# A change to a kernel

A Trainium2 kernel in Tile. Each change is traced through the code before it is run; then its result is given, and at the end why.

## The reference

~~~python
import jax, jax.numpy as jnp
from jax import lax
import numpy as np
D_MODEL = 1024
BATCH = 1
SEQ = 1024
DEPTH = 1
GRID_W = 64
CTX_LEN = 256
D_MIX = D_MODEL
D_ATTN = D_MIX // 2
D_CONV = D_MIX - D_ATTN
HEAD_DIM = 64
N_HEADS = D_ATTN // HEAD_DIM
WIN_H = 8
WIN_W = 16
CONV_K = 3
ROPE_THETA = 10000.0
RMS_EPS = 1e-6
SPLIT_POINTS = (D_ATTN, 2 * D_ATTN, 3 * D_ATTN, 4 * D_ATTN,
                4 * D_ATTN + D_CONV, 4 * D_ATTN + 2 * D_CONV, 4 * D_ATTN + 3 * D_CONV)
D_IN = 4 * D_ATTN + 4 * D_CONV
kernel_name = "hybrid_natten_shortconv_dit_block"
def rmsnorm(x, g):
    xf = x.astype(jnp.float32)
    y = xf * lax.rsqrt(jnp.mean(xf * xf, axis=-1, keepdims=True) + RMS_EPS)
    return (y * g.astype(jnp.float32)).astype(x.dtype)
def adaln(cond, w_ada, b_ada):
    m = jax.nn.silu(cond) @ w_ada + b_ada
    return jnp.split(m, 3, axis=-1)
def heads(t):
    return t.reshape(*t.shape[:-1], N_HEADS, HEAD_DIM)
def axial_rope(t, n_cols):
    S = t.shape[1]
    nf = HEAD_DIM // 4
    inv = ROPE_THETA ** (-jnp.arange(nf, dtype=jnp.float32) / nf)
    pos = jnp.arange(S, dtype=jnp.int32)
    row = (pos // n_cols).astype(jnp.float32)
    col = (pos % n_cols).astype(jnp.float32)
    ang = jnp.stack([row[:, None] * inv, col[:, None] * inv], axis=1)
    cos = jnp.cos(ang)[:, None, :, None, :]
    sin = jnp.sin(ang)[:, None, :, None, :]
    tf = t.astype(jnp.float32).reshape(*t.shape[:-1], 2, 2, nf)
    rot = jnp.stack([-tf[..., 1, :], tf[..., 0, :]], axis=-2)
    return (tf * cos + rot * sin).reshape(t.shape).astype(t.dtype)
def neighbourhood_attention(q, k, v, kc, vc, rpb):
    Bn, S, H, Dh = q.shape
    rows = S // GRID_W
    wh = min(WIN_H, rows)
    scale = Dh ** -0.5
    q_plain = q.reshape(Bn, rows, GRID_W, H, Dh)
    q_rot = axial_rope(q, GRID_W).reshape(Bn, rows, GRID_W, H, Dh)
    k_rot = axial_rope(k, GRID_W).reshape(Bn, rows, GRID_W, H, Dh)
    v_g = v.reshape(Bn, rows, GRID_W, H, Dh)
    qi = jnp.arange(rows)
    row_start = jnp.clip(qi - wh // 2, 0, rows - wh)
    row_idx = row_start[:, None] + jnp.arange(wh)[None, :]
    k_rows = k_rot[:, row_idx]
    v_rows = v_g[:, row_idx]
    cols = jnp.arange(GRID_W)
    col_start = jnp.clip(cols - WIN_W // 2, 0, GRID_W - WIN_W)
    col_valid = (cols[None, :] >= col_start[:, None]) & (cols[None, :] < col_start[:, None] + WIN_W)
    dr = row_idx - qi[:, None] + (WIN_H - 1)
    dc = jnp.clip(cols[None, :] - cols[:, None] + (WIN_W - 1), 0, 2 * WIN_W - 2)
    bias = rpb[:, dr[:, None, :, None], dc[None, :, None, :]].astype(jnp.float32)
    s_lat = jnp.einsum('biqhd,birkhd->bhiqrk', q_rot, k_rows,
                       preferred_element_type=jnp.float32) * scale + bias
    s_lat = jnp.where(col_valid[:, None, :], s_lat, -jnp.inf)
    s_ctx = jnp.einsum('biqhd,blhd->bhiql', q_plain, kc,
                       preferred_element_type=jnp.float32) * scale
    n_lat = wh * GRID_W
    s = jnp.concatenate([s_lat.reshape(*s_lat.shape[:4], n_lat), s_ctx], axis=-1)
    p = jax.nn.softmax(s, axis=-1).astype(v.dtype)
    p_lat = p[..., :n_lat].reshape(s_lat.shape)
    p_ctx = p[..., n_lat:]
    o = (jnp.einsum('bhiqrk,birkhd->biqhd', p_lat, v_rows)
         + jnp.einsum('bhiql,blhd->biqhd', p_ctx, vc))
    return o.reshape(Bn, S, H * Dh)
def context_attention(qc, kc, vc):
    Bn, L, H, Dh = qc.shape
    s = jnp.einsum('blhd,bmhd->bhlm', qc, kc, preferred_element_type=jnp.float32) * (Dh ** -0.5)
    p = jax.nn.softmax(s, axis=-1).astype(vc.dtype)
    return jnp.einsum('bhlm,bmhd->blhd', p, vc).reshape(Bn, L, H * Dh)
def centred_short_conv(u, w, b):
    L = u.shape[1]
    pad = CONV_K // 2
    up = jnp.pad(u, ((0, 0), (pad, pad), (0, 0)))
    y = b
    for i in range(CONV_K):
        y = y + up[:, i:i + L] * w[i]
    return y
def gated_short_conv(u, bg, cg, zc, conv_w, conv_b):
    return bg * centred_short_conv(cg * u, conv_w, conv_b) * jax.nn.silu(zc)
def hybrid_layer(x, ctx, c, c_ctx, w_ada, b_ada, norm_g, w_in, q_norm_g, k_norm_g,
                 rpb, conv_w, conv_b, w_out, update_ctx):
    shift, scale, gate = adaln(c, w_ada, b_ada)
    shift_c, scale_c, gate_c = adaln(c_ctx, w_ada, b_ada)
    h = rmsnorm(x, norm_g) * (1 + scale[:, None]) + shift[:, None]
    hc = rmsnorm(ctx, norm_g) * (1 + scale_c) + shift_c
    q, k, v, za, u, bg, cg, zc = jnp.split(h @ w_in, SPLIT_POINTS, axis=-1)
    q = rmsnorm(heads(q), q_norm_g)
    k = rmsnorm(heads(k), k_norm_g)
    if update_ctx:
        qc, kc, vc, zac, uc, bgc, cgc, zcc = jnp.split(hc @ w_in, SPLIT_POINTS, axis=-1)
    else:
        kc, vc = jnp.split(hc @ w_in[:, D_ATTN:3 * D_ATTN], 2, axis=-1)
    kc = rmsnorm(heads(kc), k_norm_g)
    vc = heads(vc)
    attn = neighbourhood_attention(q, k, heads(v), kc, vc, rpb) * jax.nn.silu(za)
    conv = gated_short_conv(u, bg, cg, zc, conv_w, conv_b)
    x_new = x + gate[:, None] * (jnp.concatenate([attn, conv], axis=-1) @ w_out)
    if update_ctx:
        qc = rmsnorm(heads(qc), q_norm_g)
        attn_c = context_attention(qc, kc, vc) * jax.nn.silu(zac)
        conv_c = gated_short_conv(uc, bgc, cgc, zcc, conv_w, conv_b)
        ctx_new = ctx + gate_c * (jnp.concatenate([attn_c, conv_c], axis=-1) @ w_out)
    else:
        ctx_new = ctx
    return x_new, ctx_new
def setup_inputs(seed: int = 0) -> dict:
    key = jax.random.key(seed)
    ks = jax.random.split(key, 14)
    f32 = jnp.float32
    x = jax.random.normal(ks[0], (BATCH, SEQ, D_MODEL), f32)
    c = jax.random.normal(ks[1], (BATCH, D_MODEL), f32)
    ctx = jax.random.normal(ks[2], (BATCH, CTX_LEN, D_MODEL), f32)
    c_ctx = jax.random.normal(ks[3], (D_MODEL,), f32)
    w_ada = jax.random.normal(ks[4], (DEPTH, D_MODEL, 3 * D_MODEL), f32) * (0.5 * D_MODEL ** -0.5)
    b_ada = jax.random.normal(ks[5], (DEPTH, 3 * D_MODEL), f32) * 0.01
    norm_g = 1.0 + 0.1 * jax.random.normal(ks[6], (DEPTH, D_MODEL), f32)
    w_in = jax.random.normal(ks[7], (DEPTH, D_MODEL, D_IN), f32) * D_MODEL ** -0.5
    q_norm_g = 1.0 + 0.1 * jax.random.normal(ks[8], (DEPTH, HEAD_DIM), f32)
    k_norm_g = 1.0 + 0.1 * jax.random.normal(ks[9], (DEPTH, HEAD_DIM), f32)
    rpb = 0.1 * jax.random.normal(ks[10], (DEPTH, N_HEADS, 2 * WIN_H - 1, 2 * WIN_W - 1), f32)
    conv_w = jax.random.normal(ks[11], (DEPTH, CONV_K, D_CONV), f32) * CONV_K ** -0.5
    conv_b = 0.01 * jax.random.normal(ks[12], (DEPTH, D_CONV), f32)
    w_out = jax.random.normal(ks[13], (DEPTH, D_MIX, D_MODEL), f32) * D_MIX ** -0.5
    return {"x": x, "c": c, "ctx": ctx, "c_ctx": c_ctx, "w_ada": w_ada, "b_ada": b_ada,
            "norm_g": norm_g, "w_in": w_in, "q_norm_g": q_norm_g, "k_norm_g": k_norm_g,
            "rpb": rpb, "conv_w": conv_w, "conv_b": conv_b, "w_out": w_out}
def reference(x, c, ctx, c_ctx, w_ada, b_ada, norm_g, w_in, q_norm_g, k_norm_g,
              rpb, conv_w, conv_b, w_out):
    for l in range(DEPTH):
        x, ctx = hybrid_layer(x, ctx, c, c_ctx, w_ada[l], b_ada[l], norm_g[l], w_in[l],
                              q_norm_g[l], k_norm_g[l], rpb[l], conv_w[l], conv_b[l], w_out[l],
                              update_ctx=(l < DEPTH - 1))
    return x
_drawn_inputs = setup_inputs
def setup_inputs(seed=0):
    import zlib
    import numpy as np
    out = dict(_drawn_inputs(seed))
    spreads = {}
    factors = {'ctx': 6.223,
     'b_ada': 7.052,
     'q_norm_g': 8.0,
     'k_norm_g': 8.0,
     'rpb': 50.423,
     'conv_b': 36.693}
    for name, (base, spread) in spreads.items():
        noise = np.random.default_rng([zlib.crc32(name.encode()), seed]).standard_normal(out[name].shape)
        drawn = base * np.exp(spread * noise) if base else spread * noise
        out[name] = __import__('jax').numpy.asarray(drawn.astype(out[name].dtype))
    for name, factor in factors.items():
        out[name] = (out[name] * factor).astype(out[name].dtype)
    return out
~~~

## The kernel

This version passes the check below. Parts that the changes do not touch are left out, as marked.

~~~python
from contextlib import ExitStack
import numpy as np
import concourse.bacc as bacc
import concourse.bass as bass
import concourse.tile as tile
from concourse import mybir
from concourse.bass_utils import run_bass_kernel_spmd
F32 = mybir.dt.float32
F32R = mybir.dt.float32r
BF16 = mybir.dt.bfloat16
AF = mybir.ActivationFunctionType
ALU = mybir.AluOpType
# ... lines 13 to 15 left out
P = 128
D = 1024
T = 1024
L = 256
KT = D // P
GW, GH = 64, 16
NB = 8
NH, HD = 8, 64
NPAIR = NH // 2
NEG = -1.0e30
CTXT = 3
K_HALVES = [4, 5, 6, 0], [1, 2, 3, 7]
TICKS = [2, 3, 3, 4, 4, 4, 4, 1] + [4, 4, 4, 1] + [4, 4, 4, 2] + [4, 4, 4, 1] + 3 * [4, 4, 3, 1] + [3, 2, 3, 1]
# ... lines 29 to 37 stand in the diff
    "row5 sel5 fc041 ab5 u05 fc140 u15 fc042 hi05 fc141 hi15 lo05 pr6 ch6 lo15 sq8 cl6 q3 fc142 fc050 row6",
    "sq9 sel6 fc051 ab6 u06 fc150 root2 u16 fc052 hi06 fc151 hi16 lo06 pr7 lo16 fc152 ch7 row7 cl7 q4 fc060",
    "sel7 rg0 fc061 qh0 ab7 fc160 qh1 ql0 q5 fc062 qh2 u07 qh3 fc161 u17 hi07 Rt2 ql1 q6 fc162 hi17 lo07",
    "fc070 qh4 lo17 qh5 fc170 qh6 ql2 q7 e0 e1 e2 e3 fc071 qh7 ql3 fc171 R2 ql4 fc072 conv0 ql5 ql6 fc172",
# ... lines 42 to 44 left out
CQ, CK, CV, CZA, CU, CBG, CCG, CZC = (512 * i for i in range(8))
def body(tc, es, x, xb, xt, cb_, ct, w_mod, w_gate, b_ada, w_grp, w_col, q_g, k_g, bias, w_out, vecs, cst, out):
    nc = tc.nc
    strict = []
    class ordered:
        def __init__(self, engine):
            self.engine, self.last = engine, None
        def __getattr__(self, name):
            emit = getattr(self.engine, name)
            if self not in strict or name == "dma_start" and self is not sp:
                return emit
            def chained(*a, **kw):
                i = emit(*a, **kw)
                if self.last:
# ... lines 59 to 63 left out
    sp = ordered(nc.sync)
# ... lines 65 to 69 left out
    def mm3(ps, ah, al, bh, bl, first, last):
        i = pe.matmul(ps, ah, bh, start=first, stop=False)
        pe.matmul(ps, ah, bl, start=False, stop=False)
        pe.matmul(ps, al, bh, start=False, stop=last)
# ... lines 74 to 78 left out
    dr = es.enter_context(tc.tile_pool(name="dr", bufs=1, space=DRAM))
    def many(name, n, shape):
        return [dr.tile(shape, F32, name=f"{name}{i}")[:] for i in range(n)]
    o_d = many("o_d", NPAIR, [P, T])
    y_d = many("y_d", KT, [P, T])
    g_d = dr.tile([1, D], F32, name="g_d")
    rope_d = dr.tile([P, 2048], F32, name="rope_d")
    rs_d = many("rs_d", NPAIR, [2, 2, 512])
    z_d = many("z_d", NPAIR, [P, T])
    q_d = many("q_d", NPAIR, [P, 2, 4, 2, 256])
    k_d = many("k_d", NPAIR, [P, 4, 2, 256])
# ... lines 90 to 96 stand in the diff
    vec = cp.tile([P, P], F32, name="vec")
    nvec = vecs.shape[0]
# ... lines 99 to 105 stand in the diff
    oner = cp.tile([P, 64], F32R, name="oner")
    act.copy(oner[:, 0:1], few[:, 4:5])
    ones = oner[:, 0:1]
# ... lines 109 to 114 stand in the diff
    cw = vecT[:, 40:52]
    cb = vecT[:, 52:56]
    hs = ExitStack()
    hpool = hs.enter_context(sbuf("hpool", side="right"))
# ... lines 119 to 121 left out
    def more_h(ks):
        for k in ks:
            t = place(k, [P, 2, T], F32R, f"h{k}")
            hh.append(t[:, 0])
            hl.append(t[:, 1])
    cvp = hs.enter_context(sbuf("cvp", side="right"))
    bp = hs.enter_context(sbuf("bp", side="right"))
    b1 = bp.tile([P, KT], F32, name="b1")
    fill_up(bp, 192)
    hcs = es.enter_context(ExitStack())
    hcp = hcs.enter_context(sbuf("hcp"))
    hc = []
    def chunk_load(col, k):
        raw = wpp.tile([P, 3, P], F32, name="wr", tag="wr", bufs=5)
        sp.dma_start(raw[:].rearrange("p a n -> p (a n)"), w_grp[NPAIR if col == CU else (col - CQ) // P, k])
        return raw
    def chunk_split(raw):
        raw = raw[:].rearrange("p a b -> p (a b)")
# ... lines 140 to 165 left out
    def normed(qn, ps, scale, n):
        for h in range(n):
            cols = slice(h * HD, (h + 1) * HD)
            act.activation(qn[:, cols], ps[:, cols], AF.Identity, scale=scale[:, h:h + 1])
    stores = []
    def spill(dst, src):
        stores.append(lambda: sp.dma_start(dst, src.bitcast(F32)))
# ... lines 173 to 205 left out
    def ctx_products(ch):
        acc = [psm.tile([P, 512], F32, name="cacc", tag="U", bufs=2) for _ in range(2)]
        for k in range(KT):
            wh, _, both_ = ch[k]
# ... lines 210 to 220 left out
    def normed_ctx(pp, acc, scales):
        two, vs = [], next_vs()
# ... lines 223 to 239 left out
    def proj_tile(ch, t):
        ps = bank("pacc", "OOSS"[t % 4])
# ... lines 242 to 246 left out
        raws = []
# ... lines 248 to 269 left out
        for queue in chores:
# ... lines 271 to 288 left out
    def unit(col):
# ... lines 290 to 295 left out
        for half in range(2):
            cols = slice(half * 512, (half + 1) * 512)
            for k in range(KT):
                if k % 2 == 0:
                    yield None
                if k == 0:
# ... lines 302 to 304 left out
                    ps = psm.tile([P, 512], F32, name="pu", tag="U", bufs=2)
                if k % 2 == 0:
                    tick = 4 * half + k // 2
                    if nxt and tick == 0:
                        raws = unit_load(nxt)
# ... lines 310 to 313 left out
    def blocked(v):
        return v.rearrange("p (b r c) -> p b r c", b=2, r=16)
# ... lines 316 to 321 left out
    def conv_group(i, done=None):
# ... lines 323 to 329 left out
        def multiplied(half, ps):
            def product():
                dve.tensor_tensor(natural(cu[:, 1:T + 1], half), blocked(ps[:]), blocked(ub[half][:]), ALU.mult)
# ... lines 333 to 353 left out
        def taps(half, n):
            def middle():
                cvs.append(cvp.tile([P, 512], F32, name="cv", tag="cv", bufs=2))
# ... lines 357 to 370 left out
        def gains():
            for half, ps in sorted(done[CBG].items()) if done else ():
                chore(None, lambda half=half, ps=ps: times(half, ps, False), slow)
            for got in unit(CBG + i * P) if not done else ():
                if got:
                    half, ps = got
# ... lines 377 to 380 left out
        def gates():
            z, zs = [], []
# ... lines 383 to 390 left out
            for half in range(2):
                chore(None, lambda half=half: times(half, zs[half][:], done), slow)
            yield "stage"
        for part in (gains, gates) if done else (gates, gains):
            yield from part()
    held = []
    def silus(z):
        out = []
        for half, ps in z:
            out.append(cvp.tile([P, 512], F32, name="zs", tag="ub", bufs=2))
            act.activation(out[half], ps, AF.Silu)
        while held:
            for v in held.pop():
                act.activation(v, v, AF.Silu)
        return out
    def attn_group(f):
        def keep(half, ps):
            z = cvp.tile([P, 512], F32, name="z", tag="ub", bufs=2)
            act.copy(z, ps)
            sp.dma_start(z_d[f][:, half * 512:(half + 1) * 512], z)
        for got in unit(z_col(f)):
            if got:
# ... lines 413 to 420 stand in the diff
        pool.dma_start(ri_d[p].rearrange("h (x c) -> (h x) c", c=16), ri)
    def load_sums(f, half, rb, queue):
# ... lines 423 to 429 stand in the diff
    cxp = wps.enter_context(sbuf("cxp"))
    xs = ExitStack()
    xp = xs.enter_context(sbuf("xp"))
    sl = xs.enter_context(sbuf("sl", side="right"))
    pst = ExitStack()
    ps0 = pst.enter_context(psum("ps0"))
# ... lines 436 to 439 left out
    def load_x(t):
        if t < 4:
            if t % 2 == 0:
                pair.append(place(6 + t // 2, [P, 2, D], F32, "xn"))
            xn[t] = pair[t // 2][:, t % 2]
        else:
            xn[t] = xp.tile([P, D], F32, name="xn", tag="xn", bufs=4)[:]
        sp.dma_start(xn[t], xb[t * P:(t + 1) * P] if t < NB else cb_[(t - NB) * P:(t - NB + 1) * P])
# ... lines 448 to 456 left out
    acc0 = [{}, {}, {}]
    for u, half in (0, 0), (2, 0), (0, 1), (2, 1), (1, 0), (1, 1):
        acc0[u][half] = ps0.tile([P, 512], F32, name=f"acc{u}{half}", tag=f"acc{u}{half}")
# ... lines 460 to 474 left out
    def products(k):
        mods[k] = tr()
        for kt in range(KT):
            g = 32 * (kt % 4)
            pe.matmul(mods[k][g:g + 32, :2 * P], c32[:, kt], slabs[k][:, kt], start=kt < 4, stop=kt >= 4, skip_group_check=True)
    def row_copy(k):
        rows[k] = cvp.tile([P, 2 * P], F32, name="rw", tag="ub", bufs=2)
        act.copy(rows[k], mods[k][:, :2 * P])
# ... lines 483 to 485 left out
    def modulation(k):
        a = ab[:, k].rearrange("p (w j) -> p j w", w=2)
        dve.tensor_scalar(a[:, 1], mods[k][:, 2:4], b1[:, k:k + 1], ng[:, k:k + 1], ALU.add, ALU.mult)
        dve.tensor_scalar(a[:, 0], mods[k][:, 0:2], bsh[:, k:k + 1], None, ALU.add)
    scaled = {}
    def scale(key, src, r, k, w):
        odd = key[1] if w else key[0]
        hw = bmp.tile([P, 3 * 384 if odd % 2 else 512], F32, name="hw", tag=("kc_s", "bt")[odd % 2], bufs=2)
        scaled[key] = hw[:, :src.shape[1]]
# ... lines 495 to 502 stand in the diff
        dve.tensor_tensor(v, early(k), spread_r[0], ALU.mult)
        scaled["v", k] = v[:]
    def scale_early(k):
        hw = bmp.tile([P, 3 * 384], F32, name="hw", tag="bt", bufs=2)
        scaled[0, k] = hw[:, :512]
        dve.tensor_scalar(scaled[0, k], scaled["v", k], ab[:, k, 1:2], ab[:, k, 0:1], ALU.mult, ALU.add)
    def shift_high(key, hi, k, w):
        if ("v", k) in scaled and key == (0, k):
            act.activation(hi, scaled["v", k], AF.Identity, bias=ab[:, k, 0:1], scale=ab[:, k, 1:2])
            return
        act.activation(hi, scaled[key], AF.Identity, bias=ab[:, k, 2 * w:2 * w + 1])
    def shift_low(key, lo, hi, k, w):
        if ("v", k) in scaled and key == (0, k):
            scaled.pop(("v", k))
            dve.tensor_tensor(lo, scaled.pop(key), hi.bitcast(F32), ALU.subtract)
            return
        dve.scalar_tensor_tensor(lo, scaled.pop(key), ab[:, k, 2 * w:2 * w + 1], hi.bitcast(F32), ALU.add, ALU.subtract)
# ... lines 520 to 527 left out
    def cast_chunk(raws, k):
        raw = raws[k][:].rearrange("p a b -> p (a b)")
        w = wpp.tile([P, 2, 384], F32R, name="w", tag="w", bufs=12)
        act.copy(w[:, 0], raw)
        raws[k] = raw, w
    def rest_of_chunk(raws, k):
        raw, w = raws[k]
        dve.tensor_tensor(w[:, 1], raw, w[:, 0].bitcast(F32), ALU.subtract)
        raws[k] = w[:, 0], w[:, 1], w[:, :, P:384]
# ... lines 537 to 544 left out
    gkc1 = cp.tile([P, 1, HD], F32, name="gkc")
    gkc = gkc1[:]
    tables = []
    def gains(i):
        rw, gqk = tables[0]
        if i == 0:
            pool.tensor_scalar(gqk[:, 0], gqk[:, 0], 0.125, None, ALU.mult)
            pool.tensor_tensor(gkc1[:, 0], gqk[:, 0], gqk[:, 1], ALU.mult)
            tables.append(sl.tile([P, 2, NB, 2, HD], F32, name="rg", tag="slab", bufs=3))
        n, k = divmod(i, 2)
        rraw = rw[:, 512 * n:512 * n + 512].rearrange("p (b d) -> p b d", d=HD)
        dve.tensor_tensor(tables[1][:, n, :, k], rraw, gqk[:, k:k + 1].broadcast_to([P, NB, HD]), ALU.mult)
        if i == 3:
            sp.dma_start(rope_d, tables[1][:].rearrange("p n b k d -> p (n b k d)"))
    def context_high(k):
        if k % 4 == 0:
            hc.append(hcp.tile([P, KT // 2, 2, L], F32R, name="hc", tag="AB"[k // 4]))
        scale(("c", k), xc[k // 2][:, k % 2], spread_r[2][:, :L], k, 1)
        shift_high(("c", k), hc[k // 4][:, k % 4, 0], k, 1)
    def context_low(k):
# ... lines 565 to 573 stand in the diff
        "c": lambda k: chunks.update({k: chunk_load(CU, k)}), "q": lambda k: ch.update({k: chunk_load(CQ, k)}),
        "e": lambda k: load_ct(k), "g": lambda i: tables.append(gains_load()),
        "sq": lambda t: square(t), "root": lambda g: root(g),
        "Rt": lambda g: copies.update({g: spread_rows(g)}), "R": lambda g: copies[g](),
        "pr": lambda k: products(k), "row": lambda k: row_copy(k), "sel": lambda k: selected(k), "ab": lambda k: modulation(k),
# ... lines 579 to 585 stand in the diff
        "warm": keep_clock, "Hi": lambda k: context_high(k), "Lo": lambda k: context_low(k),
        "conv": lambda i: conv_step(),
    }
    def do(steps):
# ... lines 590 to 596 stand in the diff
        next(group0[0])
        do_acts()
        do_dves()
    group0 = []
    more_h(range(6))
    do(LOADS)
    keep_clock(6)
# ... lines 604 to 606 left out
    act.activation(c2[:].rearrange("p k a -> p a k"), vecT[:, 0:16].rearrange("p (a k) -> p a k", a=2), AF.Silu)
    dve.tensor_scalar(b1, bsc, 1.0, None, ALU.add)
    onef = cp.tile([P, 32], F32, name="onef")
    pool.memset(onef, 1.0)
    c32 = cvp.tile([P, KT, 32], F32, name="c32", tag="cv", bufs=2)
    pool.memset(c32, 0.0)
    act.copy(c32[:, :, 0:2], c2)
    keep_clock(14)
# ... lines 615 to 626 left out
    def bank(name, tag):
        return (pss if tag == "S" else psm).tile([P, 512], F32, name=name, tag=tag, bufs=2)
    uw = hs.enter_context(sbuf("uw", side="right"))
    class gate_row:
# ... lines 631 to 635 left out
        def load(self, kt):
            at, tag = ((bmp, "kc_s"), (uw, "uraw"))[kt % 2]
# ... lines 638 to 640 left out
        def add(self, kt):
            for nh, w in enumerate(self.w.pop(kt)):
                ga = self.acc[:, nh * 512:(nh + 1) * 512]
                dve.scalar_tensor_tensor(ga, w, c2[:, kt, 0:1], ga, ALU.mult, ALU.add)
        def split(self):
            self.parts = []
            for nh, tag in enumerate(("cv", "ub")):
                two = [cvp.tile([P, 512], F32R, name="gp", tag=tag, bufs=2) for _ in range(2)]
                halves(*two, self.acc[:, nh * 512:(nh + 1) * 512])
                self.parts.append(two)
        def sum(self):
            for nh in range(2):
                ps = psm.tile([P, 512], F32, name="pgate", tag="U", bufs=2)
# ... lines 654 to 660 left out
        for step, size in list(rows.ap)[1:]:
# ... lines 662 to 665 left out
    def seen(v, j, cols=None):
        lo, hi = cols or span(j)
        return v.rearrange("p (c r) -> p c r", r=16)[:, lo:hi, 5 * (j % 2):12 + 4 * (j % 2)]
    def twelve(v, j):
        lo, hi = span(j)
        return v.rearrange("p (c r) -> p c r", r=16)[:, lo:hi, 4 * (j % 2):12 + 4 * (j % 2)]
    def cells(v, j, cols=None):
        at = span(j)
        lo, hi = cols or at
        return v[:, (lo - at[0]) * 12:(hi - at[0]) * 12].rearrange("p (c r) -> p c r", r=12)[:, :, j % 2:]
    class head:
# ... lines 677 to 688 left out
            self.kc = bmp.tile([P, 2, L], F32R, name="kc_s", tag="kc_s", bufs=2)
# ... lines 690 to 697 left out
        def masks(self):
            self.bt = bmp.tile([P, 3, 384], F32, name="bt", tag="bt", bufs=2)
# ... lines 700 to 763 left out
    def both(v, n, part=slice(0, 31)):
        lo, hi = span(2 * (n % 4))
        return v[:, :, part.start * 12:min(part.stop, hi - lo) * 12]
    def maxima_of(n):
        lo, hi = span(2 * (n % 4))
# ... lines 769 to 773 left out
    def maxima(e):
        blocks = turned(e) if e < 4 * NH else []
# ... lines 776 to 783 left out
        def back():
            for i in range(nb):
                pe.transpose(pm[:, 256 + i * P:256 + (i + 1) * P], rm[:, i:i + 1].broadcast_to([P, P]), ident)
            v, step = mg[:, blocks[0] * P:], (blocks[-1] - blocks[0]) * P or P
# ... lines 788 to 790 left out
    def weighted(hd_):
# ... lines 792 to 801 left out
        last = len(sides[0]) - 1
        for k in range(last + 1):
            for side in sides:
                j, dst, src = side[k]
                pe.matmul(dst, hd_.v[:, j], src, start=k == 0, stop=k == last, skip_group_check=True)
    def quarter(n):
# ... lines 808 to 810 left out
        left = do_frees(1) + 2 if n > 2 else 3
# ... lines 812 to 834 left out
        def biased():
            sb = sbs[n] = sb_new()
            bt = now[0][1].bt[:].rearrange("p v n -> p (v n)")[:, :1128].rearrange("p (a n) -> p a n", a=2)
# ... lines 838 to 848 left out
        for _ in range(n > 0):
# ... lines 850 to 867 left out
        for _ in range(ticks - (n > 0)):
# ... lines 869 to 874 left out
    def fillers():
        for unit_ in (attn_group(0), conv_group(1), attn_group(1), conv_group(2), attn_group(2), attn_group(3), conv_group(3)):
            for got in unit_:
                if got is None:
                    yield
# ... lines 880 to 882 left out
    follows.update(zip(units, units[1:]))
    fill = fillers()
    pps = ExitStack()
    pp = pps.enter_context(sbuf("ppn"))
    sq = pp.tile([P, 4, HD + 1], F32, name="sq")
    vss += [pp.tile([P, 2, 2, HD], F32, name=f"vs{i}")[:] for i in range(3)]
    pool.memset(sq[:, :, HD:], EPS)
    rope = pp.tile([P, 2, NB, 2, HD], F32, name="rope")
    sp.dma_start(rope[:].rearrange("p a b k d -> p (a b k d)"), rope_d)
# ... lines 892 to 942 stand in the diff
            loaded[z_col(0)] = unit_load(z_col(0))
        if 1 <= n <= KT:
            gate.load(n - 1)
        if n == NT - 3:
            act.activation(few[:, 5:6], ones, AF.Exp)
        if n == NT - 6:
            heads[0].masks()
            heads[0].load_k()
# ... lines 951 to 964 stand in the diff
            next(fill)
        if n < NT:
            tiles[n] = proj_tile(ch, t)
            if n == 0:
                do(CONTEXT)
        else:
            for _ in range((4, 3, 1)[n - NT]):
                next(fill)
        if 5 <= n < 9:
            for _ in range(2):
                next(group0)
        if n == 9:
            for _ in group0:
                pass
        if 0 < n <= NT:
# ... lines 980 to 983 left out
            if n % 2 == 0:
                q, r = divmod(n - 1, NB)
                spill_v(q, r - 1, vs)
        if t == at + 1 and n < NT:
            ctx_sums(pp, cacc)
            cscales = [head_scale(pp, a, 2) for a in cacc]
        if 1 < n <= NT + 1:
            m, r = n - 2, (n - 2) % NB
            qn = rms_normed(pp, tiles[m], scales.pop(m))
        while waiting:
            waiting.pop(0)()
        if 4 <= t and p + 1 < NPAIR:
            nxt.append(chunk_split(raws.pop(0)))
        if 1 < n <= NT + 1:
            tiles[m] = rotated(pp, rope, qn, r)
# ... lines 999 to 1006 stand in the diff
        if n == KT + 3:
            gate.split()
        if n == KT + 5:
            gate.sum()
        if t == at and n < NT:
            cacc = ctx_products(ch)
        if n % 2 == 0 and n >= 4:
            waiting.append(turn_qk(pp, (n - 4) // NB, [tiles.pop(n - 4), tiles.pop(n - 3)], (n - 4) % NB))
        if t == at + 3 and n < NT:
            waiting.append(turn_kc(pp, p, *kc))
    while waiting:
        waiting.pop(0)()
    flush()
# ... lines 1020 to 1041 stand in the diff
        sp.dma_start(ri, rs_d[f].rearrange("h b (x c) -> (h b x) c", c=16))
        cols = [slice(half * 512, (half + 1) * 512) for half in range(2)]
        zs = [ap.tile([P, 512], F32, name="zs", tag="zs", bufs=2) for _ in cols]
        for v, c in zip(zs, cols):
            sp.dma_start(v, z_d[f][:, c])
        yield
        dve.reciprocal(ri, ri)
        sp.dma_start(ri_d[f].rearrange("h (x c) -> (h x) c", c=16), ri)
        held.append(zs)
        chore(lambda: silus(()))
        yield
        while held:
            yield
        for v, c in zip(zs, cols):
            tb, rb = (ap.tile([P, 512], F32, name=n, tag=n, bufs=1) for n in ("tb", "rb"))
            half = cols.index(c)
            sp.dma_start(tb, o_d[f][:, c])
            load_sums(f, half, rb, sp)
            yield
            dve.tensor_tensor(v, v, rb, ALU.mult)
            dve.tensor_tensor(tb, tb, v, ALU.mult)
            sp.dma_start(y_d[f][:, c], tb)
            yield
    with sbuf("att") as ap, psum("psb") as psb:
        sbank = psb.tile([P, 2, 512], F32, name="pss")
        strict[:] = every
        mx = ap.tile([P, T], F32, name="mx")
        sb_new = lambda: ap.tile([P, 2, 384], F32, name="sb", tag="sb", bufs=8)
        mg = ap.tile([P, T], F32, name="mg")
        heads[0].load_v()
        for n in range(len(TICKS)):
            h, g = divmod(n, 4)
            if 0 < h < NH and g == 1:
                heads[h].load_v()
            if h + 1 < NH and g:
# ... lines 1077 to 1161 stand in the diff
            for c in tiles_:
                (ah, al), (bh, bl) = left[q, i], right[q, i]
                at = slice(c * P, (c + 1) * P)
                for n, (v, w) in enumerate(((ah, bh), (ah, bl), (al, bh))):
# ... lines 1166 to 1234 stand in the diff
        add(c2_[c], c, m11[c])
# ... lines 1236 to 1251 stand in the diff
        put(m22[c], 4 + c, 1)
    head_, tail = slice(0, 384), slice(384, 512)
    for c in range(3):
# ... lines 1255 to 1267 stand in the diff
    nf = HD // 4
    inv = np.power(10000.0, -np.arange(nf, dtype=np.float64) / nf).astype(np.float32)
    at = np.arange(NB)[None, :, None]
    row = ((p // 16)[:, None, None] + 8 * (at % 2)).astype(np.float32)
    col = ((p % 16)[:, None, None] + 16 * (at // 2)).astype(np.float32)
# ... lines 1273 to 1277 left out
    parts = [np.eye(P), comb, cos, sin]
    return np.concatenate([a.reshape(P, -1).astype(np.float32) for a in parts], axis=1)
# ... lines 1280 to 1292 left out
def kernel(**inputs):
# ... lines 1294 to 1300 left out
    cols = [[CQ + p * P, CK + p * P, CV + p * P] for p in range(NPAIR)] + [[CU, CBG, CCG]]
# ... lines 1302 to 1316 left out
~~~

## The check

Each version is built for the chip and then run in the instruction-level simulator with its race detector on. The run must end, and the outputs must be finite and agree with the reference within bounds. A version can fail by a data race, a semaphore race, a deadlock, NaN or inf, wrong values, a read of memory that it has not written, or a refusal by the build. The simulator fills memory that was never written with NaN and refuses most reads of bytes that still belong to an earlier tile. Tile gives a tile its slot at its first write; tiles of one tag take their slots in the order in which the code first writes them, while other ready work may be reordered; a deadlock over slots is found when the kernel is built. The race detector takes semaphore waits and drains, with what follows from them, as order. Queue order serves between TensorE's matmuls and transposes, except in the row-tile case below; on another engine it does not order a compute instruction's write after an earlier compute instruction's read, whatever the distance. It also counts as data races, when nothing orders them, two engines on one PSUM bank and 32-partition quadrant, reads included; two matmuls from different row tiles of one tiling mode into one bank and quadrant; and two Pool instructions in which different Q7 cores both read or both write the same 16 partitions, the cores being counted from each operand's start partition. A wait on an engine's compute instruction covers its earlier compute instructions. Most reads of SBUF or PSUM bytes last written under another tensor's name are refused, padding included.

## Change 1, to the kernel above

~~~diff
--- before.py
+++ after.py
@@ -29,9 +29,9 @@
 EPS = 1e-6
 LOADS = "x0 x1 x2 x3 s0 c0 s1 c1 x4 x5 x6 x7 t10 t11 s2 t02 t12 c2"
 STEPS = [
-    "sq0 T000 sq1 T010 sq2 T001 sq3 T011 more root0 warm4 Rt0 pr0 s3 t03 t13 c3 R0 ch0 v00 v01 row0 cl0 sel0",
+    "sq0 T0 sq1 T1 sq2 warm2 T2 sq3 warm4 T3 more root0 warm8 Rt0 pr0 s3 t03 t13 c3 R0 ch0 v00 v01 row0 cl0 sel0",
     "warm5 ab0 pr1 s4 u00 hi00 ch1 lo00 fc000 row1 cl1 sel1 sq4 fc001 ab1 u01 fc002 hi01 sq5 lo01 fc010 fc011",
-    "sq6 fc012 sq7 root1 Rt1 R1 u10 t04 pr2 u11 t14 c4 s5 hi10 hi11 fc100 lo10 row2 lo11 fc101 ch2 sel2 cl2",
+    "sq6 fc012 sq7 root1 fill10 Rt1 R1 u10 t04 pr2 u11 t14 c4 s5 hi10 hi11 fc100 lo10 row2 lo11 fc101 ch2 sel2 cl2",
     "fc102 ab2 u02 t05 fc110 pr3 u12 t15 c5 s6 hi02 hi12 lo02 fc111 row3 lo12 fc020 ch3 fc112 cl3 sel3 fc021",
     "ab3 u03 t06 fc120 u13 t16 c6 n0 n1 fc022 hi03 fc121 hi13 lo03 pr4 s7 lo13 ch4 fc122 cl4 row4 sel4 fc030",
     "ab4 u04 t07 fc130 u14 t17 c7 fc031 hi04 fc131 hi14 lo04 fc032 lo14 ch5 fc132 cl5 pr5 g0 q0 q1 q2 fc040",
@@ -90,7 +90,7 @@
     v_d = many("v_d", NPAIR, [P, 2, NB + 2, HD])
     kc_d = many("kc_d", NPAIR, [P, 2, L])
     ri_d = many("ri_d", NPAIR, [2, T])
-    w_d = many("w_d", 4, [P, 5, 2, 512])
+    w_d = many("w_d", 4, [P, 2, D])
     cp = es.enter_context(sbuf("cp"))
     ci = cp.tile([P, P + 2], F32, name="ci")
     ident = ci[:, 0:P]
@@ -99,7 +99,6 @@
     sp.dma_start(vec[:nvec], vecs)
     sp.dma_start(ci, cst[:, 0:P + 2])
     few = cp.tile([P, 8], F32, name="few")
-    gcol = cp.tile([P, KT], F32, name="gcol")
     pool.memset(few[:, 0:4], -0.5)
     pool.memset(few[:, 4:5], 1.0)
     mhalf = few[:, 0:4]
@@ -109,6 +108,8 @@
     vecT = es.enter_context(sbuf("vp", side="right")).tile([P, nvec], F32, name="vecT")
     def fill_up(pool_, n):
         pool_.tile([P, n // 4], F32, name="pad")
+    zeros = cp.tile([P, P], BF16, name="zeros")
+    pool.memset(zeros, 0.0)
     c2 = cp.tile([P, KT, 2], F32, name="c2")
     ab = cp.tile([P, KT, 4], F32, name="ab")
     ng, bsh, bsc = vecT[:, 16:24], vecT[:, 24:32], vecT[:, 32:40]
@@ -413,8 +414,7 @@
                 chore(lambda got=got: keep(*got))
             else:
                 yield
-    def recip(p, pl):
-        ri = pl.tile([P, 16], F32, name="ri")
+    def recip(p, ri):
         pool.dma_start(ri, rs_d[p].rearrange("h b (x c) -> (h b x) c", c=16))
         yield
         dve.reciprocal(ri, ri)
@@ -423,7 +423,7 @@
         for i in range(2):
             queue.dma_start(rb[64 * i:64 * i + 64],
                             ri_d[f][i:i + 1, half * 512:(half + 1) * 512].broadcast_to([64, 512]))
-    prs = ExitStack()
+    prs = es.enter_context(ExitStack())
     bmp = prs.enter_context(sbuf("bmp"))
     wps = ExitStack()
     wpp = wps.enter_context(sbuf("wpp"))
@@ -495,8 +495,8 @@
         dve.scalar_tensor_tensor(scaled[key], src, ab[:, k, 2 * w + 1:2 * w + 2], r, ALU.mult, ALU.mult)
     def early(k):
         return acc0[(0, 2)[k]][1]
-    def transposed(k, i):
-        for t in (2 * i, 2 * i + 1):
+    def transposed(t):
+        for k in range(2):
             pe.transpose(early(k)[:, t * P:(t + 1) * P], xn[t][:, k * P:(k + 1) * P], ident)
     def normed_early(k):
         v = bmp.tile([P, 512], F32, name="hw", tag="kc_s", bufs=2)
@@ -565,9 +565,11 @@
         shift_low(("c", k), hc[k // 4][:, k % 4, 1], hc[k // 4][:, k % 4, 0], k, 1)
     warm = cvp.tile([P, 512], BF16, name="warm", tag="ub", bufs=2)
     pool.memset(warm, 0.0)
-    def keep_clock(n):
+    def keep_clock(n, late=False):
+        v = zeros[:].rearrange("p (o n) -> p o n", o=1).broadcast_to([P, 4, P]) if late else warm
+        ps = acc0[1][1][:].rearrange("p (a n) -> p a n", a=4) if late else acc0[1][1]
         for _ in range(n):
-            pe.matmul(acc0[1][1], warm[:, :P], warm, start=True, stop=True)
+            pe.matmul(ps, zeros if late else warm[:, :P], v, start=True, stop=True)
     copies = {}
     does = {
         "x": lambda t: load_x(t), "n": lambda t: load_x(NB + t), "t": lambda h, k: load_t(h, k), "s": lambda k: load_slab(k),
@@ -579,7 +581,7 @@
         "ch": lambda k: cast_chunk(chunks, k), "cl": lambda k: rest_of_chunk(chunks, k),
         "qh": lambda k: cast_chunk(ch, k), "ql": lambda k: rest_of_chunk(ch, k),
         "u": lambda h, k: scale((h, k), xh[h, k][:], spread_r[h][:], k, 0) if (h, k) in xh else scale_early(k),
-        "T": lambda h, k, i: transposed(k, i), "v": lambda h, k: normed_early(k), "more": lambda: more_h(range(6, KT)),
+        "T": lambda t: transposed(t), "fill": lambda n: keep_clock(n, True), "v": lambda h, k: normed_early(k), "more": lambda: more_h(range(6, KT)),
         "hi": lambda h, k: shift_high((h, k), half_of(hh[k], h), k, 0),
         "lo": lambda h, k: shift_low((h, k), half_of(hl[k], h), half_of(hh[k], h), k, 0),
         "fc": lambda h, k, i: first_columns(h, k, i), "rg": lambda i: gains(i),
@@ -590,7 +592,7 @@
         for word in steps.split():
             name = word.rstrip("0123456789")
             at = word[len(name):]
-            does[name](*([int(at)] if name == "warm" else map(int, at)))
+            does[name](*([int(at)] if name in ("warm", "fill") else map(int, at)))
     def conv_step():
         if not group0:
             group0.append(conv_group(0, {u: acc0[n] for n, u in enumerate((CU, CBG, CCG))}))
@@ -892,51 +894,29 @@
     gate = gate_row()
     tiles, scales, waiting, nxt, raws = {}, {}, [], [], []
     NT = NPAIR * NB
-    wsum, high, low = [], {}, {}
+    wsum = []
     def load_blocks(i):
         for fs in K_HALVES:
-            wsum.append(bmp.tile([P, 3 * 384], F32R, name="ws", tag="bt", bufs=2)[:, :D])
-            sp.dma_start(wsum[-1].bitcast(F32), w_out[0, fs[i] * P:(fs[i] + 1) * P])
-    def piece(tag):
-        return uw.tile([P, 4, P], F32R, name="wp", tag=tag, bufs=4)[:].rearrange("p a b -> p (a b)")
+            wsum.append(bmp.tile([P, 3 * 384], F32, name="ws", tag="bt", bufs=2)[:, :D])
+            sp.dma_start(wsum[-1], w_out[0, fs[i] * P:(fs[i] + 1) * P])
     def add_blocks(i, step):
-        (a11, a21), (a12, a22) = blocks = [[v[:, :512], v[:, 512:]] for v in wsum]
-        (b11, b21), (b12, b22) = [[v.bitcast(F32) for v in two] for two in blocks]
-        def high_of(q, v, tag):
-            high[q] = piece(tag)
-            act.copy(high[q], v)
-        def low_of(q, v, dst):
-            dve.tensor_tensor(dst, v, high[q].bitcast(F32), ALU.subtract)
-            low[q] = dst
-        if step == 0:
-            high_of(0, b11, "uh")
-            dve.tensor_tensor(b22, b21, b22, ALU.add)
-            dve.tensor_tensor(b21, b11, b21, ALU.subtract)
-        if step == 1:
-            low_of(0, b11, piece("ul"))
-            dve.tensor_tensor(b11, b22, b11, ALU.subtract)
-            dve.tensor_tensor(b12, b12, b11, ALU.subtract)
-            high_of(1, b22, "uh")
-            high_of(4, b21, "uh")
+        (a11, a21), (a12, a22) = ([v[:, :512], v[:, 512:]] for v in wsum)
         if step == 2:
-            high_of(2, b11, "ul")
-            high_of(3, b12, "ul")
-            low_of(1, b22, a22)
-            low_of(4, b21, a21)
-            low_of(2, b11, a11)
-            low_of(3, b12, a12)
-            for q in range(5):
-                spill(w_d[i][:, q, 0], high.pop(q))
-                spill(w_d[i][:, q, 1], low.pop(q))
-            wsum.clear()
+            dve.tensor_tensor(a22, a21, a22, ALU.add)
+            dve.tensor_tensor(a21, a11, a21, ALU.subtract)
+        if step == 3:
+            dve.tensor_tensor(a11, a22, a11, ALU.subtract)
+            dve.tensor_tensor(a12, a12, a11, ALU.subtract)
+            for k in range(2):
+                spill(w_d[i][:, k], wsum.pop(0))
     def flush():
         while stores:
             stores.pop(0)()
     for n in range(NT + 3):
         p, t = divmod(n, NB)
         at = 2 if p < NPAIR - 1 else 0
-        if 1 <= t and p + 1 < NPAIR:
-            raws += [chunk_load(CQ + (p + 1) * P, k) for k in ([t - 1] if t < NB - 1 else [t - 1, t])]
+        if t and p + 1 < NPAIR:
+            raws.append(chunk_load(CQ + (p + 1) * P, t))
         if n == 0:
             loaded[z_col(4)] = unit_load(z_col(4))
         if n == NT - 8:
@@ -951,14 +931,16 @@
         if n == NT - 5:
             heads[0].load_q()
         flush()
-        blocks = divmod(n - 9, 4)
-        if 9 <= n < 25 and blocks[1] == 0:
+        blocks = divmod(n - 6, 5)
+        if 6 <= n < 26 and blocks[1] == 0:
             load_blocks(blocks[0])
         if n == 16:
-            sp.dma_start(gcol, g_d.rearrange("o (t p) -> p (o t)", p=P))
+            sp.dma_start(ab[:, :, 0], g_d.rearrange("o (t p) -> p (o t)", p=P))
         if t == 0 and 0 < n < NT:
             nxt += map(chunk_split, raws)
             ch, nxt, raws = nxt, [], []
+        if t == 0 and p + 1 < NPAIR:
+            raws.append(chunk_load(CQ + (p + 1) * P, 0))
         if n == 0:
             next(group0)
         if n == NT - 4:
@@ -999,8 +981,8 @@
         if t == at + 2 and n < NT:
             kc = normed_ctx(pp, cacc, cscales)
         do_dves()
-        if 9 <= n < 25 and blocks[1]:
-            add_blocks(blocks[0], blocks[1] - 1)
+        if 6 <= n < 26 and blocks[1] in (2, 3):
+            add_blocks(*blocks)
         if 2 <= n < KT + 2:
             gate.add(n - 2)
         do_acts()
@@ -1020,22 +1002,36 @@
     pps.close()
     wps.close()
     s_banks.close()
-    vs_ = ExitStack()
+    vs_ = es.enter_context(ExitStack())
     prp = vs_.enter_context(sbuf("prp"))
-    vts = [prp.tile([P, NB + 2, HD], F32, name=f"v{i}") for i in range(2)]
-    left = {}
-    def left_tile(q, i, pl, tag):
-        if tag in "AB":
-            if i % 2 == 0:
-                left[q] = pl.tile([P, 2, 2, 512], F32R, name="left", tag="AB"[i // 2])
-            return left[q][:, i % 2]
-        return pl.tile([P, 2, 512], F32R, name="left", tag="left", bufs=6)[:]
-    def load_left(q, pl, tag, queue, steps=range(4)):
-        for i in steps:
-            two = left_tile(q, i, pl, tag)
-            queue.dma_start(two.bitcast(F32).rearrange("p l c -> p (l c)"),
-                            w_d[i][:, {1: 0, 5: 1, 6: 2, 3: 3, 7: 4}[q]].rearrange("p l c -> p (l c)"))
-            left[q, i] = two[:, 0], two[:, 1]
+    vts = [prp.tile([P, NB + 2, HD], F32, name=f"v{i}", tag=f"v{i}") for i in range(2)]
+    ri_last = prp.tile([P, 64], F32, name="ri")
+    left_raw, raw_y = {}, {}
+    def left_rows(q, i):
+        if q in (1, 2, 4):
+            f = K_HALVES[q != 1][i]
+            return w_out[0, f * P:(f + 1) * P, 512 * (q == 4):512 * (q == 4) + 512]
+        k, c = {6: (0, 0), 7: (0, 1), 3: (1, 0), 5: (1, 1)}[q]
+        return w_d[i][:, k, c * 512:c * 512 + 512]
+    def load_left(q, tag):
+        left_raw[q] = hcp.tile([P, 4, 512], F32, name="wraw", tag=tag)
+        for i in range(4):
+            sp.dma_start(left_raw[q][:, i], left_rows(q, i))
+    def load_y(v, f, queue=None):
+        (queue or sp).dma_start(v, y_d[f])
+        raw_y[f] = v.rearrange("p (a n) -> p a n", a=2)
+    def early_loads(n):
+        if n in (30, 31):
+            load_left(*((1, "A"), (5, "B"))[n - 30])
+        if n == 32:
+            for f in (4, 5):
+                load_y(bmp.tile([P, 3 * 384], F32, name="y", tag="bt", bufs=2)[:, :T], f)
+        if n in (33, 34):
+            two = prp.tile([P, 2, T], F32, name="y", tag="AB"[n - 33])
+            load_y(two[:, 0], (6, 1)[n - 33])
+            if n == 33:
+                load_y(two[:, 1], 0)
+            return two[:, 1]
     gating = []
     def gated(f):
         ri = ap.tile([P, 16], F32, name="ri", tag="ri", bufs=4)
@@ -1077,85 +1073,56 @@
                 nx = heads[h + 1]
                 for load in ((nx.masks, nx.load_q), (nx.load_k,), ())[g - 1]:
                     load()
-            if n in (30, 31):
-                load_left(1, hcp, "A", sp, range(2 * n - 60, 2 * n - 58))
+            place_2 = early_loads(n) if n < 35 else place_2
             quarter(n)
             if ready:
                 p = ready.pop()
                 if p < NPAIR - 1:
                     gating.append(gated(p))
                 else:
-                    reciprocals = recip(p, cp)
+                    reciprocals = recip(p, ri_last[:, :16])
                     next(reciprocals)
         for step in gating:
             for _ in step:
                 do_acts()
                 do_dves()
-    vs_.close()
-    prs.close()
+        load_y(place_2, 2)
     strict[:] = every + [sp]
     op = es.enter_context(sbuf("op"))
     pss = es.enter_context(psum("pso"))
-    raw_y, t1, t2, right = {}, {}, {}, {}
-    def load_y(f):
-        raw_y[f] = op.tile([P, 2, 512], F32, name=f"y{f}")
-        if f != NPAIR - 1:
-            act.dma_start(raw_y[f][:].rearrange("p a n -> p (a n)"), y_d[f])
-            return
-        parts = []
-        for half in range(2):
-            cols = slice(half * 512, (half + 1) * 512)
-            zs, rb = (op.tile([P, 512], F32, name=n, tag="zr", bufs=4) for n in ("zs", "rb"))
-            act.dma_start(zs, z_d[f][:, cols])
-            act.dma_start(raw_y[f][:, half], o_d[f][:, cols])
-            load_sums(f, half, rb, pool)
-            parts.append((zs, rb))
-        return parts
-    def gate_last(parts):
-        for half, (zs, rb) in enumerate(parts):
-            tb = raw_y[NPAIR - 1][:, half]
-            act.activation(zs, zs, AF.Silu)
-            dve.tensor_tensor(tb, tb, zs, ALU.mult)
-            dve.tensor_tensor(tb, tb, rb, ALU.mult)
+    t1, t2, left, right = {}, {}, {}, {}
     def y_block(k, i, half):
         f = K_HALVES[k][i]
         return (blocked if f < NPAIR else by_row)(raw_y[f][:, half])
-    def combine(dst, v, w):
-        dve.tensor_tensor(blocked(dst[:]), v, w, ALU.subtract)
+    def early_tile():
+        for i in range(4):
+            pl, tag = ((bmp, "kc_s"), (bmp, "kc_s"), (prp, "v0"), (prp, "v1"))[i]
+            yield pl.tile([P, 512 if i < 2 else 640], F32, name="t1", tag=tag, bufs=2 if i < 2 else 1)[:, :512]
     def combined(q, steps=range(4)):
         for i in steps:
-            if q == 5:
-                t1[i] = op.tile([P, 512], F32, name="t1", tag="t", bufs=4)
-                combine(t1[i], y_block(0, i, 1), y_block(0, i, 0))
-            if q == 6:
-                t2[i] = rp.tile([P, 512], F32, name="t2", tag="t", bufs=4)
-                combine(t2[i], y_block(1, i, 1), blocked(t1[i][:]))
-            if q == 7:
-                t1[i] = op.tile([P, 512], F32, name="t3", tag="t", bufs=4)
-                combine(t1[i], y_block(1, i, 1), y_block(0, i, 1))
-            if q == 4:
-                combine(t2[i], y_block(1, i, 0), blocked(t2[i][:]))
-    def split(dst, v, view):
-        hi, lo = view(dst[:, 0]), view(dst[:, 1])
+            if q in (5, 7):
+                t1[i] = next(t1_tiles[q])
+                v, w = y_block(q == 7, i, 1), y_block(0, i, q == 7)
+            elif q == 6:
+                v, w = y_block(1, i, 1), blocked(t1[i])
+                t2[i] = rp.tile([P, 512], F32, name="t2", tag="t", bufs=4)[:]
+            else:
+                v, w = y_block(1, i, 0), blocked(t2[i])
+            dve.tensor_tensor(blocked((t1 if q in (5, 7) else t2)[i]), v, w, ALU.subtract)
+    t1_tiles = {q: early_tile() for q in (5, 7)}
+    def split(pl, name, bufs, v, view):
+        two = pl.tile([P, 2, 512], F32R, name=name, tag=name, bufs=bufs)
+        hi, lo = view(two[:, 0]), view(two[:, 1])
         act.copy(hi, v)
         dve.tensor_tensor(lo, v, hi.bitcast(F32), ALU.subtract)
-        return dst[:, 0], dst[:, 1]
+        return two[:, 0], two[:, 1]
     def split_right(q, pl, steps=range(4)):
         for i in steps:
-            v = {1: lambda: y_block(0, i, 0), 2: lambda: y_block(1, i, 0), 3: lambda: y_block(1, i, 1)}.get(q)
-            v = v() if v else blocked((t1 if q in (5, 7) else t2)[i][:])
-            right[q, i] = split(pl.tile([P, 2, 512], F32R, name="right", tag="right", bufs=8)[:], v, blocked)
-    def load_rows(q):
-        raws = []
-        for i in range(4):
-            f = K_HALVES[1][i]
-            raw = rp.tile([P, 512], F32, name="wraw", tag="wraw", bufs=4)
-            raws.append((raw, left_tile(q, i, rp, "left")))
-            sp.dma_start(raw, w_out[0, f * P:(f + 1) * P, 512 * (q == 4):512 * (q == 4) + 512])
-        return raws
-    def split_left(q, raws):
-        for i, (raw, two) in enumerate(raws):
-            left[q, i] = split(two, raw[:], lambda v: v)
+            v = y_block(q > 1, i, q == 3) if q < 4 else blocked((t1 if q in (5, 7) else t2)[i])
+            right[q, i] = split(pl, "right", 8, v, blocked)
+    def split_left(q, pl, steps=range(4)):
+        for i in steps:
+            left[q, i] = split(pl, "left", 6, left_raw[q][:, i], lambda v: v)
     every_tile = range(4)
     def product(q, ps, tiles_=every_tile, first=False, cols=slice(0, 512)):
         for i in range(4):
@@ -1166,69 +1133,82 @@
                     pe.matmul(ps[c][:, cols], v[:, at], w[:, cols], start=first and i == 0 and n == 0,
                               stop=i == 3 and n == 2, skip_group_check=True)
     def residual(c, half):
-        m = rp.tile([P, 512], F32, name="m", tag="m", bufs=12)
+        m = rp.tile([P, 512], F32, name="m", tag="m", bufs=16)
         sp.dma_start(m, xt[c, :, half * 512:(half + 1) * 512])
         return m
     def add(ps, c, m, cols=slice(0, 512)):
-        dve.scalar_tensor_tensor(m[:, cols], ps[:, cols], gcol[:, c:c + 1], m[:, cols], ALU.mult, ALU.add)
+        dve.scalar_tensor_tensor(m[:, cols], ps[:, cols], ab[:, c, 0:1], m[:, cols], ALU.mult, ALU.add)
     def put(m, c, half, cols=slice(0, 512)):
         sp.dma_start(out[c, :, half * 512 + cols.start:half * 512 + cols.stop], m[:, cols])
     def four(tags):
         return [bank("pout", tag) for tag in tags]
     def step(k):
-        if k == 1:
-            for f in K_HALVES[0]:
-                load_y(f)
         if k == 2:
             for _ in reciprocals:
                 pass
-            load_left(5, op, "left", act)
-        if 4 <= k < 8:
-            split_right(1, op, [k - 4])
-        if k == 7:
-            for f in K_HALVES[1][:2]:
-                load_y(f)
+        if k < 4:
+            split_right(1, op, [k])
+            split_left(1, op, [k])
+        if k in (4, 5):
+            combined(5, range(2 * k - 8, 2 * k - 6))
+        if k in (5, 6):
+            split_right(5, op, range(2 * k - 10, 2 * k - 8))
+        if k in (7, 8):
+            split_left(5, op, [k - 7])
+    late = [op.tile([P, T], F32, name="y", tag="y", bufs=2)[:] for _ in range(2)]
     for k, _ in enumerate(fill):
         do_dves()
         do_acts()
         step(k)
-    combined(5)
     while soon or slow:
         do_dves()
         do_acts()
-    last_parts = load_y(NPAIR - 1)
-    split_right(5, op)
-    load_y(K_HALVES[1][3])
     hs.close()
     rp = es.enter_context(sbuf("rp", side="right"))
-    a = four("SSCC")
-    c5 = four("OOUU")
+    last = NPAIR - 1
+    raw_y[last] = late[0].rearrange("p (a n) -> p a n", a=2)
+    parts = []
+    for half in range(2):
+        cols = slice(half * 512, (half + 1) * 512)
+        zs, rb = (rp.tile([P, 512], F32, name=n, tag="t", bufs=4) for n in ("zs", "rb"))
+        sp.dma_start(zs, z_d[last][:, cols])
+        sp.dma_start(raw_y[last][:, half], o_d[last][:, cols])
+        load_sums(last, half, rb, pool)
+        parts.append((raw_y[last][:, half], zs, rb))
+    load_y(late[1], 7, pool)
+    load_left(2, "A")
+    m12, m22 = zip(*[(residual(c, 1), residual(4 + c, 1)) for c in every_tile])
     m11 = [residual(c, 0) for c in every_tile]
-    rows2 = load_rows(2)
-    load_left(6, rp, "left", sp, range(2))
-    m12 = [residual(c, 1) for c in every_tile]
-    m22 = [residual(4 + c, 1) for c in every_tile]
     split_right(2, rp, range(2))
-    gate_last(last_parts)
-    split_left(2, rows2)
+    split_left(5, op, [2])
+    for tb, zs, rb in parts:
+        act.activation(zs, zs, AF.Silu)
+        dve.tensor_tensor(tb, tb, zs, ALU.mult)
+        dve.tensor_tensor(tb, tb, rb, ALU.mult)
+    split_left(5, op, [3])
+    load_left(6, "B")
+    split_left(2, rp)
     split_right(2, rp, range(2, 4))
     combined(6)
     split_right(6, rp)
+    a = four("SSCC")
+    c5 = four("OOUU")
     product(1, a, first=True)
-    for c in every_tile:
-        add(a[c], c, m11[c])
-    load_left(6, rp, "left", sp, range(2, 4))
     for c in every_tile:
         product(5, c5, [c], first=True)
         add(c5[c], c, m12[c])
         add(c5[c], 4 + c, m22[c])
-    load_left(3, op, "left", sp)
-    split_right(3, op)
-    combined(7)
+    for c in every_tile:
+        add(a[c], c, m11[c])
+    load_left(3, "A")
     c2_ = four("OOUU")
     product(2, c2_, first=True)
-    load_left(7, hcp, "A", sp)
-    rows4 = load_rows(4)
+    split_left(6, rp)
+    load_left(7, "B")
+    split_right(3, op)
+    split_left(3, op)
+    load_left(4, "A")
+    combined(7)
     split_right(7, op)
     combined(4)
     for c in every_tile:
@@ -1236,16 +1216,19 @@
         put(m11[c], c, 0)
     for c in every_tile:
         product(6, a, [c])
+    m21 = [residual(4 + c, 0) for c in every_tile]
     split_right(4, rp)
-    m21 = [residual(4 + c, 0) for c in every_tile]
+    split_left(7, op, range(2))
     for c in every_tile:
         add(a[c], c, m12[c])
-    split_left(4, rows4)
     c3 = four("OOUU")
     for c in every_tile:
         product(3, c3, [c], first=True)
         add(c3[c], c, m12[c])
         put(m12[c], c, 1)
+        if c == 0:
+            split_left(7, op, range(2, 4))
+            split_left(4, rp)
     for c in every_tile:
         product(7, a, [c])
         add(a[c], 4 + c, m22[c])
@@ -1255,13 +1238,13 @@
         product(4, a, [c])
         add(a[c], 4 + c, m21[c])
         put(m21[c], 4 + c, 0)
-    last = {3: bank("pout", "O")}
+    end = {3: bank("pout", "O")}
     add(a[3], 7, m21[3], tail)
     product(4, a, [3], cols=head_)
-    product(4, last, [3], first=True, cols=tail)
+    product(4, end, [3], first=True, cols=tail)
     add(a[3], 7, m21[3], head_)
     put(m21[3], 7, 0, head_)
-    add(last[3], 7, m21[3], tail)
+    add(end[3], 7, m21[3], tail)
     put(m21[3], 7, 0, tail)
 def constants():
     p = np.arange(P)
~~~

### Trace

1. Hunks in order.
 - STEPS words: `T` takes one tile index; `fill10` and more `warm` are added.
 - `w_d` becomes `[P, 2, D]`; `gcol` goes; `zeros` BF16 joins `cp`.
 - `recip` takes its tile from the caller.
 - `prs` and `vs_` now live until `es` closes.
 - `transposed` loops over k; `keep_clock` has a late form.
 - `add_blocks` works in place and spills unsplit blocks; `chunk_load` comes at each t; gate column goes to `ab[:, :, 0]`.
 - Output stage: raw left rows in `hcp` A/B, early y loads in `bmp`/`prp`, `t1` in `kc_s`, `v0`, `v1`, splitting in `op`/`rp`, `m` bufs 16.

2. Word parsing. "T0" gives name `T`, digits "0", so `transposed(0)`; "fill10" is listed with "warm" and gives `keep_clock(10, True)`. T0 to T3 with k in 0,1 write the same eight blocks of `early(0)` and `early(1)` as before, each after its x load, and "more" still follows T3.

3. Does `fill10` destroy a partial sum? It writes `acc0[1][1]`, which is unit 1, half 1. The first half-1 product, "fc100", stands after `fill10` in the same string, and "fc1" words appear nowhere earlier. The output `[P,4,P]` is 512 fp32, one bank; stationary and moving are BF16 from `zeros`, written by `pool.memset(zeros, 0.0)`. The late branch does not read `warm`. The PSUM page's `first_mm` rule concerns groups open in that bank; none is open.

4. Block algebra. Step 2: a22←a21+a22, a21←a11−a21. Step 3: a11←a22−a11, a12←a12−a11. The removed code did the same in order. Spill k=0 stores [a11', a21'], k=1 stores [a12', a22']. `left_rows`: 6→(0,0), 7→(0,1), 3→(1,0), 5→(1,1). The old map gave 5=b22, 6=b11, 3=b12, 7=b21: agreement. q=1 reads `K_HALVES[0]` columns 0:512; 2 and 4 read `K_HALVES[1]`, the latter from column 512. These match too.

5. Timing of blocks: loads at n=6, 11, 16, 21; adds at 8/9, 13/14, 18/19, 23/24; the spill queued at n=9 is flushed at n=10, before the load at 11. The last flush is n=25, and `heads[0].masks()` takes "bt" at NT-6=26. Two "bt" slots suffice, and `wsum.pop(0)` twice empties the list.

6. `ab[:, :, 0]` at n=16: its old readers are modulation, scale and shift words, in STEPS, and context in `do(CONTEXT)` at n=0, which uses columns 2 and 3. All are traced before the DMA. `gate.sum()` is at n=13, so `g_d` has its writer. Shapes are `[P,8]` both sides.

7. Chunks: at t=0 chunk 0 is loaded after the swap, then one per t. Before the pop at t=4 chunks 0..4 live: five, equal to bufs=5. At t=7 chunks 3..7 live before the pop: five again. At the next t=0 the remaining four are split before the new load. No slot cycle arises.

8. Does the fill loop reach k=8? `step(8)` alone makes `left[5, 1]`; missing it would be a KeyError. Each unit yields None 8 times. Four attention units give 32; three conv groups of four units give 96; total 128. Consumption: one at NT-4, 4+3+1 in the tail, and TICKS sums to 25+13+14+13+36+9=110; total 119. Nine trips remain, k=0..8. Some fill lines are left out, but the old code, needing k=7, fits too. `split_left(5,[1])` runs.

9. Early y loads. TICKS has 36 entries. y 4 and 5 load at n=32 into "bt"; the second waits for head 7's masks, whose release covers later readers. y 6 at n=33: about 113 fill ticks are spent, and conv group 2 ends near tick 80, so its store should be traced. y 0 and y 1 load at 33 and 34: are their stores traced by then? `gated(0)` and `gated(1)` are appended well earlier, but the lines that advance `gating` inside the quarters are left out; the final loop handles what remains. y 2 is loaded only after that loop. This stays open; if nothing advanced them, the loads would read unwritten DRAM.

10. `place_2`: n=34 returns `two[:, 1]` of tag B; n=35 keeps it; `load_y(place_2, 2)` fills it. Within A: 6 and 0; within B: 1 and 2. All distinct.

11. Slots of "left" in `op`, six. q=1 takes four, q=5 indexes 0 and 1 take two. `split_left(5, op, [2])` precedes `product(1, ...)` in the text and needs `left[1,0]` freed by that product. Is it a cycle? `product(1)` needs left[1] and right[1], finished at k<4, and PSUM banks released earlier. Nothing of it waits on ACT or DVE work behind the blocked copy. PE runs ahead, the slot frees after i=0. Index 3 follows after i=1.

12. The same place later: `split_left(7, op, range(2, 4))` at c==0 needs left[3,0] and left[3,1], read until `product(3, c3, [3])`. DVE stalls before `add(c3[1], ...)`. Products 3 for c=1..3 use the four banks OOUU, freed by the earlier `add(c2_[c], ...)`, so PE gets there without DVE. Then `product(7)` waits for left[7]. No cycle. In `rp`, q=6 follows `product(2)` and q=4 follows `product(6)`.

13. Raw tags in `hcp`: A holds 1, 2, 3, 4 and B holds 5, 6, 7; every `load_left` follows the last `split_left` of the previous occupant. An 8 KiB raw tile equals the old hc tile's size.

14. `t1`: q=5 tiles are read by `split_right(5)` and `combined(6)`, both before `combined(7)` claims the slots again. Tags "kc_s" (512) and "v0"/"v1" (640, only 512 read) match in size. Tag "t" in `rp` has zs, rb twice, then t2 after `parts` is consumed. "right" holds 8 in each pool. `m` has 16 tiles in 16 slots.

15. Operands: `y_block(..., q == 7)` passes a bool as index, which is an int in Python. Copies and subtractions are SBUF fp32 at partition 0, legal for the engines. `late[0]` is written by o_d loads before the gating multiplies; y 7 comes on the pool queue after all chores drained.

16. Space: at the end, old op 104 KiB plus rp 96; new bmp 13, prp 21.25, op 64, rp 96, hence about 5.75 KiB less. In attention prp grows by `ri_last`, 256 bytes; the total cannot be formed from printed lines.

17. Weighing: no printed line yields a fault. The riskiest accesses are the loads of `y_d[0]` and `y_d[1]` at n=33 and 34 and the attention-phase space; the riskiest slot wait is `split_left(5, op, [2])`, closed by `product(1, a, first=True)` depending on nothing behind it. The forecast is a pass, with residual weight on a build refusal or an unwritten read.

Verdict before the run: it passes the check (chance of passing: 68 in 100).

### Result

The version passed the check. It also gave the right result on a Trainium2 chip.

## Why change 1 passed

A near version produced NaN or inf:

~~~text
NonfiniteError: c32_221 has 7 nan elements, 0.01068115234375%
~~~

From that version to this one:

~~~diff
--- before.py
+++ after.py
@@ -109,4 +109,6 @@
     def fill_up(pool_, n):
         pool_.tile([P, n // 4], F32, name="pad")
+    zeros = cp.tile([P, P], BF16, name="zeros")
+    pool.memset(zeros, 0.0)
     c2 = cp.tile([P, KT, 2], F32, name="c2")
     ab = cp.tile([P, KT, 4], F32, name="ab")
@@ -564,8 +566,9 @@
     warm = cvp.tile([P, 512], BF16, name="warm", tag="ub", bufs=2)
     pool.memset(warm, 0.0)
-    def keep_clock(n, v=None):
-        v = warm[:] if v is None else v
+    def keep_clock(n, late=False):
+        v = zeros[:].rearrange("p (o n) -> p o n", o=1).broadcast_to([P, 4, P]) if late else warm
+        ps = acc0[1][1][:].rearrange("p (a n) -> p a n", a=4) if late else acc0[1][1]
         for _ in range(n):
-            pe.matmul(acc0[1][1], v[:, :P], v, start=True, stop=True)
+            pe.matmul(ps, zeros if late else warm[:, :P], v, start=True, stop=True)
     copies = {}
     does = {
@@ -579,5 +582,5 @@
         "qh": lambda k: cast_chunk(ch, k), "ql": lambda k: rest_of_chunk(ch, k),
         "u": lambda h, k: scale((h, k), xh[h, k][:], spread_r[h][:], k, 0) if (h, k) in xh else scale_early(k),
-        "T": lambda t: transposed(t), "fill": lambda n: keep_clock(n, c32[:].rearrange("p a b -> p (a b)").bitcast(BF16)), "v": lambda h, k: normed_early(k), "more": lambda: more_h(range(6, KT)),
+        "T": lambda t: transposed(t), "fill": lambda n: keep_clock(n, True), "v": lambda h, k: normed_early(k), "more": lambda: more_h(range(6, KT)),
         "hi": lambda h, k: shift_high((h, k), half_of(hh[k], h), k, 0),
         "lo": lambda h, k: shift_low((h, k), half_of(hl[k], h), half_of(hh[k], h), k, 0),
~~~

The riskiest new access is the `fill10` matmul that keeps the tensor clock up while `acc0[1][1]` is idle. `warm` uses tag "ub"; `fill10` does not read it but takes another operand. `pool.memset(zeros, 0.0)` writes a BF16 tile in `cp` under its own name, and `broadcast_to([P, 4, P])` turns 128 columns into the 512 that the bank holds. Every product is zero.

The near version passed `c32[:].rearrange("p a b -> p (a b)").bitcast(BF16)`. `c32` holds finite fp32 values, but each splits into two BF16 numbers, and the low half is arbitrary mantissa bits. Where its exponent bits are all ones it is NaN or inf.

The message fits: 128 × 8 × 32 fp32 give 65536 halves, and 7 / 65536 is 0.01068115234375%. `act.copy(c32[:, :, 0:2], c2)` fills 2048 values; about one low half in 256 has that exponent, so about 8 are expected. The message names the operand `c32`, not an output. The rule follows from the code and the number formats; the message confirms it.

The accumulator is safe too: `fc100` stands after `fill10`. That its first matmul restarts the bank is likely, since `first_columns` is not printed.

The trace in hindsight. Step 3 decided it: it quoted `pool.memset(zeros, 0.0)`, checked BF16, the 512 columns and that no half-1 product comes earlier. It used the line as proof of a writer and did not ask whether the values are finite, which is what the near version broke. One word of step 6 is false: `modulation` writes `ab` and does not read it; it is still traced before the DMA, so the conclusion stands. 

Recounted and right: TICKS sum 110, 119 of 128 fill yields spent, nine trips left; 16 `m` tiles; 200 against 194.25 KiB.

Step 9 rested on left-out lines that advance `gating`; the pass settles that `y_d[0]` and `y_d[1]` are written in time in the simulator. Step 16's attention-phase space is settled by the build, and the slot waits of steps 11 and 12 by the absence of a deadlock.

To carry over. When a dummy matmul borrows a live tile through a bitcast to a narrower float type, check the values that the reinterpreted bits give, not only that the bytes are written: low halves of fp32 can be NaN in BF16.
